# A change to a kernel

A Trainium2 kernel in raw Bass. Each change is traced through the code before it is run; then its result is given, and at the end why.

## The inputs

From the reference program:

~~~python
D_MODEL = 1024
BATCH = 1
SEQ = 256
DEPTH = 1
N_HEADS = 8
N_KV_HEADS = 2
HEAD_DIM = 64
WINDOW = 128
BLOCK = 128
ATTN_Q = N_HEADS * HEAD_DIM
ATTN_KV = N_KV_HEADS * HEAD_DIM
N_BUCKETS = 32
MAX_EXACT = N_BUCKETS // 2
MAX_DISTANCE = 128
GM_WIDTH = 512
GM_GROUPS = 4
GM_GROUP_DIM = GM_WIDTH // GM_GROUPS
GM_CHUNK = 128
IN_WIDTH = ATTN_Q + 2 * ATTN_KV + 2 * GM_WIDTH + 2 * D_MODEL
N_GROUPS = 4
EXPERTS_PER_GROUP = 8
N_EXPERTS = N_GROUPS * EXPERTS_PER_GROUP
TOP_K = 2
D_EXPERT = 512
MOE_BLOCK = 128
EPS = 1e-6
NEG = -1e30
DEPTH_2 = 2
CHUNK = 64
CONV_CH = 512
CONV_WIDTH = 3
GLA_HEADS = 4
GLA_DK = 64
GLA_DV = 128
GLA_KW = GLA_HEADS * GLA_DK
GLA_VW = GLA_HEADS * GLA_DV
GATE_RANK = 16
GATE_NORMALIZER = 16.0
GATE_LOG_MIN = -1.0
MIX_WIDTH = CONV_CH + GLA_VW
IN_WIDTH_2 = 3 * CONV_CH + 2 * GLA_KW + 2 * GLA_VW + GATE_RANK
D_FF = 2816
N_EXPERTS_2 = 8
D_FF_EXPERT = 2816
N_DENSE = (DEPTH_2 + 1) // 2
N_MOE = DEPTH_2 // 2
LN_EPS = 1e-5
RMS_EPS = 1e-6
def setup_inputs(seed=0):
    out = dict(first_inputs(seed))
    for name, value in second_inputs(seed + 1).items():
        if name != "x":
            out[name + "_2"] = value
    return out
def setup_inputs(seed=0):
    import zlib
    import numpy as np
    out = dict(_drawn_inputs(seed))
    spreads = {}
    factors = {'sinks': 4.456,
     'gm_ln_g': 3.038,
     'gm_ln_b': 2.764,
     'b_router_g': 8.0,
     'b_router_e': 3.885,
     'gk_b_2': 7.548,
     'gla_norm_w_2': 5.591}
    for name, (base, spread) in spreads.items():
        noise = np.random.default_rng([zlib.crc32(name.encode()), seed]).standard_normal(out[name].shape)
        drawn = base * np.exp(spread * noise) if base else spread * noise
        out[name] = jnp.asarray(drawn.astype(out[name].dtype))
    for name, factor in factors.items():
        out[name] = (out[name] * factor).astype(out[name].dtype)
    return out
~~~

## The kernel

This version passes the check below. Parts that the changes do not touch are left out, as marked.

~~~python
from contextlib import ExitStack
import math
import numpy as np
import concourse.bass as bass
from concourse import mybir
F32 = mybir.dt.float32
I32 = mybir.dt.int32
ALU = mybir.AluOpType
ACT = mybir.ActivationFunctionType
AX = mybir.AxisListType.X
P = 128
HALF = 64
D = 1024
KD = D // P
T = 256
TT = T // P
CH = 512
SLOTS = 6
SLOT = KD * CH
FU = 256
HEADS, HD, GROUP_HEADS = 8, 64, 4
QUAD = 4
ATTN_SCALE = HD ** -0.5
BUCKETS, MAX_EXACT, MAX_DISTANCE = 32, 16, 128
# ... lines 25 to 29 left out
F1 = 512
NE2 = 8
# ... lines 32 to 48 stand in the diff
GK_DIV, GK_MIN = 16.0, -1.0
ALPHA = 4.0 ** 0.25
# ... lines 51 to 58 left out
    return [float(n[np.argmax(bucket >= b)]) for b in range(1, BUCKETS)]
class Count:
# ... lines 61 to 66 stand in the diff
    def freed_by(self, i):
# ... lines 68 to 74 stand in the diff
            self.summed.append(i)
        return s, self.loads[s], (self.freed_by(i - SLOTS) if i >= SLOTS else None)
    def loop(self, n, body):
        base, loads = self.seq, list(self.loads)
        per = 16 * (body // SLOTS)
# ... lines 80 to 86 stand in the diff
    with ExitStack() as ctx:
        def sb(name, shape, dt=F32):
            return ctx.enter_context(nc.sbuf_tensor(name, shape, dt))
        def sem(name):
            return ctx.enter_context(nc.semaphore(name))
        ring = sb("ring", [P, SLOTS, SLOT])
        x = sb("x", [P, TT, D])
        hT = sb("hT", [P, KD, T])
# ... lines 95 to 98 left out
        ident = sb("ident", [P, P])
# ... lines 100 to 121 left out
        stat = sb("stat", [P, 128])
# ... lines 123 to 129 left out
        gate_col = sb("gate_col", [P, KD])
# ... lines 131 to 192 left out
        silu_g = view(0, 2, 2 * T)
        hid = view(1024, 2, 4 * T)
        h_tok = view(3072, TT, D)
        xT = view(5120, KD, SL)
        y_slot = view(6144, D)
        pick = view(7168, TT, SL)
# ... lines 199 to 204 stand in the diff
        ps = ctx.enter_context(nc.psum_tensor("ps", [P, 8, CH], F32))
# ... lines 206 to 216 stand in the diff
              for ph in ("moe1", "ffn", "moe2")]
        ada_step, ada_cols, cleared = (sem(s) for s in ("ada_step", "ada_cols", "cleared"))
        x_summed, x_done, x_gained = sem("x_summed"), sem("x_done"), sem("x_gained")
        x_stats, tile_ready = sem("x_stats"), sem("tile_ready")
        ada_full = [sem(f"ada_full{i}") for i in range(2)]
        got_x, got_vec, got_pos, got_spatial, got_router, got_rows = (
            sem(s) for s in ("got_x", "got_vec", "got_pos", "got_spatial", "got_router", "got_rows"))
        got_layer, got_gains = sem("got_layer"), sem("got_gains")
        stored = sem("stored")
        consts_step, first_consts, masks_ready, consts_ready = (
            sem(s) for s in ("consts_step", "first_consts", "masks_ready", "consts_ready"))
# ... lines 228 to 235 left out
        S = {s: Count(sem(s)) for s in names}
        H = {s: c.sem for s, c in S.items()}
        silu_c, exps_done, sink_exp, gk_e, gk_l, router_exp = (
            sem(s) for s in ("silu_c", "exps_done", "sink_exp", "gk_e", "gk_l", "router_exp"))
# ... lines 240 to 242 left out
        def slot(s, kt, cols):
            return ring[:, s, 0:kt * cols].rearrange("p (k n) -> p k n", k=kt)
        MOE1_SEQ = ADA_CHUNKS + 8 + 4 + 9
# ... lines 246 to 258 stand in the diff
        A_GV = 4 + 2 + 4 + 16
        A_GB = A_GV + 2 * ADA_CHUNKS - 8 - 8
        A_FIRST = 2 + 12 + 2 + 4 + 2 * ADA_CHUNKS - len(SUMMED) + 16
# ... lines 262 to 265 left out
        def _(sp):
            r = Ring()
            def load(parts, summed=False):
                s, _, free = r.take(len(parts), summed)
# ... lines 270 to 287 left out
            def expert_cols(w, e, c0, n):
                return w[bass.ds(e, 1), :, c0:c0 + n].rearrange("o (k p) n -> p (o k) n", p=P)
            def expert_spans(w, e):
                return w[bass.ds(e, 1), :, :].rearrange("o (p k) n -> p (o k) n", p=P)
            def expert_rows(w, e, c0, n):
                return w[bass.ds(e, 1), c0:c0 + n, :].rearrange("o (k p) n -> p (o k) n", p=P)
# ... lines 294 to 325 left out
            for layer in range(2):
# ... lines 327 to 330 left out
                if layer == 0:
# ... lines 332 to 334 left out
                    def load_chunk(c):
                        if c < 2:
                            sp.wait_ge(H["mix_ready"], 2)
                        else:
                            sp.wait_ge(ada_step, KD * (c - 1))
# ... lines 340 to 347 left out
                            load_chunk(2 * u - 1)
# ... lines 349 to 389 stand in the diff
            sp.wait_ge(stored, 16 * TT)
        @block.gpsimd
        def _(pool):
# ... lines 393 to 435 left out
            const(pool.affine_select(out=chunk_tril[:, :], in_=chunk_tril[:, :], compare_op=ALU.is_ge, fill=0.0,
                                     base=-1, pattern=[[-1, P]], channel_multiplier=1))
# ... lines 438 to 445 left out
            def clear(layer):
# ... lines 447 to 456 stand in the diff
                    pool.dma_start(rowB[:, i, :], v.partition_broadcast(P)).then_inc(got_rows, 16)
            clear(0)
# ... lines 459 to 464 left out
        def _(act):
            def load(dst, src, s):
                act.dma_start(dst, src, allow_slow_non_contiguous=True).then_inc(s, 16)
# ... lines 468 to 559 left out
            def dense_silu(q, i, per):
                for j in range(per):
                    act.wait_ge(q["gate_full"], i * per + (j + 1))
                    act.activation(silu_g[:, j % 2, :], ps[:, 4, :], ACT.Silu).then_inc(q["silu_done"], 1)
# ... lines 564 to 577 left out
            def second_experts():
                q = PH[2]
# ... lines 580 to 596 stand in the diff
                        bank = group()
                        dst, src = h_tok[:, t, half * CH:(half + 1) * CH], ps[:, bank, :]
                        if spans:
                            q = CH // KD
                            dst = h_tok[:, t, :].rearrange("p (k q) -> p q k", k=KD)[:, half * q:(half + 1) * q, :]
                            src = src.rearrange("p (q k) -> p q k", k=KD)
                        act.activation(dst, src, ACT.Copy).then_inc(a_free, 1)
# ... lines 604 to 650 left out
        def _(dve):
            nv, nf = [0], [0]
            def step(ins, name="dve_step", wait=True):
                c = S[name]
                c.n += 1
                ins.then_inc(c.sem, 1)
                if wait:
                    dve.wait_ge(c.sem, c.n)
                return ins
# ... lines 660 to 861 left out
            def stats(v, t, i):
                at = 84 + 12 * t + 6 * i
                return dve.bn_stats(stat[:, at:at + 6], v[:, t, i * 512:(i + 1) * 512])
# ... lines 865 to 1001 left out
            step(dve.tensor_tensor(chosen_by[:, :, 0:NE1], first, second, ALU.add), "chosen_ready", wait=False)
# ... lines 1003 to 1008 left out
            step(dve.tensor_tensor(first, first, w1.unsqueeze(2).to_broadcast([P, 2, NE1]), ALU.mult))
# ... lines 1010 to 1017 stand in the diff
                place = slot_of[:, :, 0:ne]
                step(dve.tensor_scalar(place, ps[:, b, 0:2 * ne].rearrange("p (a b) -> p a b", a=2), 1.0, None, ALU.add))
# ... lines 1020 to 1025 left out
            dve.wait_ge(cleared, 3)
# ... lines 1027 to 1041 left out
            def dense_product(q, i, per, j, unit, h):
                dve.wait_ge(q["silu_done"], i * per + (j + 1))
                dve.wait_ge(q["up_full"], i * per + (j + 1))
                dve.tensor_tensor(hid[:, unit % 2, h * 2 * T:(h + 1) * 2 * T], silu_g[:, j % 2, :], ps[:, 5, :], ALU.mult)\
                   .then_inc(q["hid_ready"], 1)
# ... lines 1047 to 1055 left out
            def weight_of(e):
                return lambda t: combine[:, t, bass.ds(e, 1)]
            def side(q, banks, i, k):
                dve.wait_ge(q["side_full"], i * len(banks) + (len(banks) + k + 1))
                return banks[k]
            def side_free(q, banks, ins, i, k):
                ins.then_inc(q["side_free"], 1)
                dve.wait_ge(q["side_free"], i * len(banks) + (len(banks) + k + 1))
# ... lines 1064 to 1073 left out
            def dispatched(q, banks, i, k, width):
                for c in range(2):
                    b = side(q, banks, i, k + c)
                    side_free(q, banks, dve.tensor_copy(xT[:, 4 * c:4 * c + 4, 0:width],
                                                        ps[:, b, 0:4 * width].rearrange("p (a b) -> p a b", a=4)), i, k + c)
# ... lines 1079 to 1088 left out
            def picked(q, banks, i, k, width):
                b = side(q, banks, i, k)
                side_free(q, banks, dve.tensor_copy(pickT[0:width, :, :], ps[0:width, b, 0:TT * P]
                                                    .rearrange("p (a b) -> p a b", a=TT)), i, k)
# ... lines 1093 to 1135 left out
            def gained_x():
# ... lines 1137 to 1148 left out
                    ins = dve.tensor_scalar(x[:, t, :], x[:, t, :], ALPHA, None, ALU.mult)
                    ins.then_inc(x_gained, 1)
# ... lines 1151 to 1157 stand in the diff
                    for t, place in enumerate(place_of(g)):
                        ins = dve.tensor_scalar(pick[:, t, 0:cap], iota[:, 0:cap], place, None, ALU.is_equal)
                    ins.then_inc(q["pick_ready"], 1)
                def build_pickw(g):
                    for t, place in enumerate(place_of(g)):
# ... lines 1163 to 1212 stand in the diff
                        ins = stats(x, t, half)
                ins.then_inc(x_stats, 1)
# ... lines 1215 to 1230 left out
            for layer in range(2):
# ... lines 1232 to 1367 left out
                else:
# ... lines 1369 to 1383 left out
                    step(dve.tensor_tensor(r2(160, 8), r2(160, 8), w1.unsqueeze(2).to_broadcast([P, 2, 8]), ALU.mult))
# ... lines 1385 to 1391 stand in the diff
                    dve.wait_ge(x_stats, 1)
# ... lines 1393 to 1407 left out
        def _(pe):
# ... lines 1409 to 1426 left out
            def free(n=1, to=ring_free):
                assert not owed[0]
                owed[0], owed_to[0] = n, to
# ... lines 1430 to 1741 left out
            def first_all(q, at):
# ... lines 1743 to 1749 left out
                pe.wait_ge(q["side_free"], 4)
                with pe.Fori(0, NE1 // 2) as i:
# ... lines 1752 to 1757 left out
                    dense_down(q, w, F1, i, per, 0, 0, True, True).then_inc(ring_free, 1)
                    w = slot(full_at(at, i, 5), F1 // P, D)
# ... lines 1760 to 1782 stand in the diff
                used = same[-1] + n if same else max(j for j in range(k, n) if banks[j] == banks[k])
                pe.wait_ge(q["side_free"], i * n + (used + 1))
                return banks[k]
            def dispatch(q, banks, i, k, picks, width):
                pe.wait_ge(q["pick_ready"], picks)
# ... lines 1788 to 1804 left out
            def combine_(q, banks, i, k, width):
                for c in range(4):
                    t, half = c // 2, c % 2
                    mm(ps[:, side(q, banks, i, k + c), :], pickT[0:width, t, :], y_slot[0:width, half * CH:(half + 1) * CH],
                       start=True, stop=True).then_inc(q["side_full"], 1)
            def weights_turned(q, banks, i, k, width):
                bank = side(q, banks, i, k)
                for t in range(TT):
                    last = tr(ps[0:width, bank, t * P:(t + 1) * P], pickw[:, t, 0:width], ident[:, :])
                last.then_inc(q["side_full"], 1)
# ... lines 1815 to 1831 left out
            def first_slots(q, at, cap):
                width, kf = EPG1 * cap, F1 // P
                first_dispatch(q, SIDE1, 5, width)
                with pe.Fori(0, NE1 // 2) as i:
# ... lines 1836 to 1846 left out
                    rows = [full_at(at, i, 4), full_at(at, i, 5)]
                    pe.wait_ge(q["hid_ready"], i * 2 + 2)
# ... lines 1849 to 1854 left out
                    last.then_inc(ring_free, 2)
                pe.wait_ge(q["y_free"], NE1 // 2 + 1)
# ... lines 1857 to 1937 stand in the diff
                pe.wait_ge(a_free, na[0])
# ... lines 1939 to 2152 left out
~~~

## The check

Each version is built for the chip and then run in the instruction-level simulator with its race detector on. The run must end, and the outputs must be finite and agree with the reference within bounds. A version can fail by a data race, a semaphore race, a deadlock, NaN or inf, wrong values, a read of memory that it has not written, or a refusal by the build. The simulator fills memory that was never written with NaN and refuses most reads of bytes that still belong to an earlier tile.

## Change 1, to the kernel above

~~~diff
--- before.py
+++ after.py
@@ -32,17 +32,22 @@
 F2 = 2816
 W2 = [min(CH, F2 - c) for c in range(0, F2, CH)]
 S2 = F2 // FU
-UNITS = F2 // CH
-TAIL = F2 - UNITS * CH
-PIECES = 4
-FREES = 2 * PIECES + 1
+FH = F2 // 2
+TH = FH // P
+KQ = KD // 2
+QUARTER = KQ * FH
+BANK_TILES = 6
+PER_HALF = 4 * KQ + TH
+def used_by(n, k):
+    first = isinstance(n, int) and n == 0
+    return n * PER_HALF + (k + 1 - (0 if first else TH))
 SL = 128
 CAP1, CAP2 = 64, 80
 EPG1, EPG2 = SL // CAP1, SL // CAP2
 ADA_CHUNKS = 6 * D // CH
 SIDE1 = (0, 1, 2, 3, 0, 1, 2)
-SIDE2 = (0, 1, 2, 3, 0, 1, 2, 3, 0)
-UP_BANKS = (7, 3)
+SIDE2 = (6, 7, 6, 7, 6, 7, 6, 7, 6)
+GATE_BANK, UP_BANK, Y_BANK = 0, 2, 4
 SUMMED = [(0, c) for c in range(4, ADA_CHUNKS)] + [(1, c) for c in range(4)]
 PARTS = 4
 GH, DK, DV, CK = 4, 64, 128, 64
@@ -61,6 +66,7 @@
     def __init__(self, sem):
         self.sem, self.n = sem, 0
 class Ring:
+    FIRST = 2
     def __init__(self):
         self.seq, self.loads = 0, [0] * SLOTS
         self.summed = []
@@ -68,7 +74,7 @@
         mine = i in self.summed
         return mine, sum((k in self.summed) == mine for k in range(i + 1))
     def take(self, dmas, summed=False):
-        i, s = self.seq, self.seq % SLOTS
+        i, s = self.seq, (self.seq + self.FIRST) % SLOTS
         self.seq += 1
         self.loads[s] += 16 * dmas
         if summed:
@@ -80,7 +86,7 @@
         self.seq += n * body
         self.loads = [v + per * n for v in self.loads]
         def at(r, j):
-            s = (base + j) % SLOTS
+            s = (base + j + self.FIRST) % SLOTS
             return s, r * per + (loads[s] + 16 * (j // SLOTS + 1)), r * body + (base + j - SLOTS + 1 - len(self.summed))
         return at
 def build(nc, a, out):
@@ -199,6 +205,10 @@
         pickw = view(7424, TT, SL)
         pickT = view(7680, TT, P)
         yT = view(7936, KD, CAP2)
+        gated2 = view(0, TH * CAP2)
+        hid2 = view(1024, TH * CAP2)
+        x_rows = view(2048, KQ, CAP2)
+        gate_sum, up_sum, dense_hid = view(0, TH, T), view(5120, TH, T), view(8576, TH, T)
         ada_w = view(3072, 2, KD, CH)
         ada_part = view(11264, 2, CH)
         first_part = view(3072, PARTS, CH)
@@ -206,11 +216,13 @@
         ring_full = [sem(f"ring_full{i}") for i in range(SLOTS)]
         ring_free = sem("ring_free")
         part_step, part_read = sem("part_step"), sem("part_read")
-        gate_piece = [sem(f"gate_piece{i}") for i in range(PIECES)]
-        up_block = sem("up_block")
-        down_piece = [sem(f"down_piece{i}") for i in range(PIECES)]
-        tail_full = {n: sem(f"tail_{n}") for n in ("gate", "up", "down")}
-        unit_free, tail_free = sem("unit_free"), sem("tail_free")
+        gate_row = [sem(f"gate_row{k}") for k in range(KQ)]
+        up_row = [sem(f"up_row{k}") for k in range(KQ)]
+        down_row = [sem(f"down_row{f}") for f in range(TH)]
+        piece_used = sem("piece_used")
+        gate_clear, y_clear = sem("gate_clear"), sem("y_clear")
+        rows_ready = sem("rows_ready")
+        sum_full, sum_free = sem("sum_full"), sem("sum_free")
         v_full, v_free, a_full, a_free = sem("v_full"), sem("v_free"), sem("a_full"), sem("a_free")
         PH = [{n: sem(f"{n}_{ph}") for n in ("gate_full", "up_full", "silu_done", "hid_ready", "y_free", "y_full",
                                              "side_full", "side_free", "pick_ready")}
@@ -246,13 +258,18 @@
         MOE1_FREE = MOE1_SEQ - len(SUMMED)
         FFN_SEQ = MOE1_SEQ + 3 * NE1 + 3 + 8
         MOE2_SEQ = FFN_SEQ + 3 * len(W2) + 8
-        def moe2_slot(j):
-            return (MOE2_SEQ + j) % SLOTS
-        gate_w, up_w = slot(moe2_slot(0), KD, CH), slot(moe2_slot(1), KD, CH)
-        down_w = slot(moe2_slot(2), CH // P, D)
-        tail_gate_w = ring[:, moe2_slot(3), 0:KD * TAIL].rearrange("p (k n) -> p k n", k=KD)
-        tail_up_w = ring[:, moe2_slot(3), KD * TAIL:2 * KD * TAIL].rearrange("p (k n) -> p k n", k=KD)
-        tail_down_w = slot(moe2_slot(4), TAIL // P, D)
+        flat = ring[:, :, :].rearrange("p s n -> p (s n)")
+        GATE_AT, UP_AT, DOWN_AT = 0, QUARTER, 2 * QUARTER
+        held_gate = flat[:, GATE_AT:UP_AT].rearrange("p (k n) -> p k n", k=KQ)
+        held_up = flat[:, UP_AT:DOWN_AT].rearrange("p (k n) -> p k n", k=KQ)
+        held_down = flat[:, DOWN_AT:DOWN_AT + TH * D].rearrange("p (f n) -> p f n", f=TH)
+        START = None
+        def side_op(i, k):
+            return k - 2 if i is START else i * len(SIDE2) + (k - 4) if not isinstance(i, int) or i else \
+                {2: 2, 3: 3, 8: 4}[k]
+        def bank_spans(cap):
+            return [(f * cap, min(BANK_TILES, TH - f) * cap) for f in range(0, TH, BANK_TILES)]
+        dense_spans = [(f, min(f + 2, TH)) for f in range(0, TH, 2)]
         C_IN2 = [(1536, 2048), (0, 512), (2048, 2560), (512, 1024), (1024, 1536), (2560, 3072)]
         SPREAD_GROUP = [2 + i + 2 * (i >= 8) for i in range(16)]
         ROWS_LN2 = 32 + 16 + 4 * 32 - 32
@@ -349,41 +366,44 @@
                     load_ffn_down(len(W2) - 1)
                     load_chunk(10)
                     load_chunk(11)
-            assert r.seq == MOE2_SEQ
+            assert r.seq == MOE2_SEQ and (MOE2_SEQ + r.FIRST) % SLOTS == 0
             wg, wu, wd = a["moe_w_gate_2"][0], a["moe_w_up_2"][0], a["moe_w_down_2"][0]
-            KP = KD // PIECES
-            def load_unit(e, c0, waits):
-                gate, up, down = expert_cols(wg, e, c0, CH), expert_cols(wu, e, c0, CH), expert_rows(wd, e, c0, CH)
-                for p in range(PIECES):
-                    sp.wait_ge(*waits(p))
-                    sp.dma_start(gate_w[:, KP * p:KP * (p + 1), :], gate[:, KP * p:KP * (p + 1), :])\
-                      .then_inc(gate_piece[p], 16)
-                sp.wait_ge(*waits(PIECES))
-                for p in range(PIECES):
-                    sp.dma_start(up_w[:, KP * p:KP * (p + 1), :], up[:, KP * p:KP * (p + 1), :])\
-                      .then_inc(up_block, 16)
-                for f in range(PIECES):
-                    sp.wait_ge(*waits(PIECES + 1 + f))
-                    sp.dma_start(down_w[:, f:f + 1, :], down[:, f:f + 1, :]).then_inc(down_piece[f], 16)
-            def load_tail(e, waits):
-                c0 = UNITS * CH
-                sp.wait_ge(*waits[0])
-                sp.dma_start(tail_gate_w, expert_cols(wg, e, c0, TAIL)).then_inc(tail_full["gate"], 16)
-                sp.wait_ge(*waits[1])
-                sp.dma_start(tail_up_w, expert_cols(wu, e, c0, TAIL)).then_inc(tail_full["up"], 16)
-                sp.wait_ge(*waits[2])
-                sp.dma_start(tail_down_w, expert_rows(wd, e, c0, TAIL)).then_inc(tail_full["down"], 16)
-            first = MOE2_SEQ - len(SUMMED) - SLOTS + 1
-            load_unit(0, 0, lambda j: (ring_free, first + max(0, j - PIECES + 1 if j <= PIECES else 2)))
-            load_tail(0, [(ring_free, first + 3), (ring_free, first + 3), (ring_free, first + 4)])
-            def more_units(e):
-                for u in range(1, UNITS):
-                    load_unit(e, u * CH, lambda j: (unit_free, e * (FREES * UNITS) + (FREES * (u - 1) + j + 1)))
-            more_units(0)
+            def left_by_ring(end):
+                sp.wait_ge(ring_free, MOE2_SEQ - len(SUMMED) - SLOTS + 1 + (end - 1) // SLOT)
+            def load_quarter(w, e, v, q, at, place, full, n):
+                for j in range(KQ):
+                    if n is None:
+                        left_by_ring(at + (j + 1) * FH)
+                    else:
+                        use = j + (at // QUARTER) * KQ
+                        sp.wait_ge(piece_used, used_by(n, use) if q else used_by(n - 1, 2 * KQ + use))
+                    sp.dma_start(place[:, j, :], expert_cols(w, e, v * FH, FH)[:, q * KQ + j, :]).then_inc(full[j], 16)
+            def load_quarters(e, v, q, n):
+                load_quarter(wg, e, v, q, GATE_AT, held_gate, gate_row, n)
+                load_quarter(wu, e, v, q, UP_AT, held_up, up_row, n)
+            def load_downs(e, v, n):
+                for f in range(TH):
+                    if n is None:
+                        left_by_ring(DOWN_AT + (f + 1) * D)
+                    else:
+                        sp.wait_ge(piece_used, used_by(n - 1, 4 * KQ + f))
+                    sp.dma_start(held_down[:, f, :], expert_rows(wd, e, v * FH, FH)[:, f, :]).then_inc(down_row[f], 16)
+            load_quarters(0, 0, 0, None)
+            load_downs(0, 0, None)
+            for place, full, w, first in ((held_gate, gate_row, wg, 0), (held_up, up_row, wu, KQ)):
+                for j in range(KQ):
+                    sp.wait_ge(piece_used, first + j + 1)
+                    sp.dma_start(place[:, j, :], expert_cols(w, 0, 0, FH)[:, KQ + j, :]).then_inc(full[j], 16)
+            for q in range(2):
+                load_quarters(0, 1, q, 1)
             with sp.Fori(1, NE2) as e:
-                load_unit(e, 0, lambda j: (unit_free, e * (FREES * UNITS) + (j + 1 - FREES)))
-                load_tail(e, [(tail_free, e * 2 - 1), (tail_free, e * 2), (PH[2]["y_full"], e)])
-                more_units(e)
+                load_quarters(e, 0, 0, e * 2)
+                load_downs(e - 1, 1, e * 2)
+                load_quarters(e, 0, 1, e * 2)
+                load_quarters(e, 1, 0, e * 2 + 1)
+                load_downs(e, 0, e * 2 + 1)
+                load_quarters(e, 1, 1, e * 2 + 1)
+            load_downs(NE2 - 1, 1, 2 * NE2)
             for t in range(TT):
                 sp.wait_ge(tile_ready, t + 1)
                 sp.dma_start(out[0][t * P:(t + 1) * P, :], x[:, t, :]).then_inc(stored, 16)
@@ -447,10 +467,9 @@
                 pool.wait_ge(H["hT_ready"], 2 + 4 * layer)
                 pool.wait_ge(a_free, A_HT[layer])
                 pool.memset(tok[:, :, :], 0.0).then_inc(cleared, 1)
-                pool.memset(y_slot, 0.0).then_inc(cleared, 1)
-                pool.memset(pickT, 0.0).then_inc(cleared, 1)
-                if layer:
-                    pool.memset(yT, 0.0).then_inc(cleared, 1)
+                if layer == 0:
+                    pool.memset(y_slot, 0.0).then_inc(cleared, 1)
+                    pool.memset(pickT, 0.0).then_inc(cleared, 1)
             def load_rows(n, one, two):
                 pool.wait_ge(H["rows_used"], n)
                 for i, v in enumerate((one, two)):
@@ -580,17 +599,39 @@
                 act.wait_ge(H["fits_ready"], 2)
                 flag = act.value_load(fits[0:1, 1:2], min_val=0, max_val=1)
                 with act.If(flag == 1):
-                    with act.Fori(0, NE2) as i:
-                        with act.Fori(0, UNITS) as u:
-                            act.wait_ge(q["gate_full"], i * (UNITS + 1) + u + 1)
-                            act.activation(silu_g[:, 0, 0:CH // P * CAP2], ps[:, 6, 0:CH // P * CAP2], ACT.Silu)\
-                               .then_inc(q["silu_done"], 1)
-                        act.wait_ge(q["gate_full"], i * (UNITS + 1) + (UNITS + 1))
-                        act.activation(silu_g[:, 0, 0:TAIL // P * CAP2], ps[:, 6, 0:TAIL // P * CAP2], ACT.Silu)\
-                           .then_inc(q["silu_done"], 1)
+                    def silu(used):
+                        act.wait_ge(piece_used, used)
+                        for b, (at, n) in enumerate(bank_spans(CAP2)):
+                            ins = act.activation(gated2[:, at:at + n], ps[:, GATE_BANK + b, 0:n], ACT.Silu)
+                        ins.then_inc(q["silu_done"], 1)
+                    def next_rows(c, up_used):
+                        for k in range(KQ):
+                            act.wait_ge(piece_used, up_used + k)
+                            act.activation(x_rows[:, k, :], xT[:, c * KQ + k, 0:CAP2], ACT.Copy).then_inc(rows_ready, 1)
+                    def new_rows(i):
+                        act.wait_ge(q["side_free"], side_op(i, 2) + 1)
+                        act.activation(x_rows, xT[:, 0:KQ, 0:CAP2], ACT.Copy).then_inc(rows_ready, KQ)
+                        act.wait_ge(q["side_free"], side_op(i, 3) + 1)
+                    new_rows(START)
+                    next_rows(1, KQ + 1)
+                    silu(3 * KQ)
+                    next_rows(0, 3 * KQ + 1)
+                    next_rows(1, used_by(1, KQ))
+                    silu(used_by(1, 3 * KQ - 1))
+                    new_rows(0)
+                    with act.Fori(1, NE2) as i:
+                        next_rows(1, used_by(i * 2, KQ))
+                        silu(used_by(i * 2, 3 * KQ - 1))
+                        next_rows(0, used_by(i * 2, 3 * KQ))
+                        next_rows(1, used_by(i * 2 + 1, KQ))
+                        silu(used_by(i * 2 + 1, 3 * KQ - 1))
+                        new_rows(i)
                 with act.Else():
-                    with act.Fori(0, NE2) as i:
-                        dense_silu(q, i, S2)
+                    def silu_all(n):
+                        act.wait_ge(sum_free, n * (4 * len(dense_spans)) + 4 * len(dense_spans))
+                        act.activation(gate_sum, gate_sum, ACT.Silu).then_inc(q["silu_done"], 1)
+                    with act.Fori(0, 2 * NE2) as n:
+                        silu_all(n)
             def tokens(spans):
                 for t in range(TT):
                     for half in range(2):
@@ -1010,8 +1051,6 @@
             step(dve.tensor_tensor(second, second, w2.unsqueeze(2).to_broadcast([P, 2, NE1]), ALU.mult))
             step(dve.tensor_tensor(combine[:, :, 0:NE1], first, second, ALU.add))
             def slots(layer, ne, cap, extra):
-                if layer:
-                    step(dve.memset(ps[:, 4:6, 0:4 * CAP2], 0.0), wait=False)
                 b = group()
                 step(dve.memset(slot_of[:, :, ne:ne + extra], -1.0), wait=False)
                 step(dve.memset(combine[:, :, ne:ne + extra], 0.0))
@@ -1151,7 +1190,6 @@
                 dve.wait_ge(x_gained, 3 * TT)
                 dve.memset(stat[:, 124:125], 0.0).then_inc(H["rows_used"], 1)
             def second_slots(q, cap):
-                halves = 2 * UNITS + 1
                 def place_of(g):
                     return [slot_of[:, t, bass.ds(g, 1)] for t in range(TT)]
                 def build_pick(g):
@@ -1163,50 +1201,133 @@
                         ins = dve.tensor_scalar(pickw[:, t, 0:cap], iota[:, 0:cap], place, combine[:, t, bass.ds(g, 1)],
                                                 ALU.is_equal, ALU.mult)
                     ins.then_inc(q["pick_ready"], 1)
-                def product(unit, part, c0, n, bank):
-                    dve.wait_ge(q["silu_done"], unit)
-                    dve.wait_ge(q["up_full"], part)
-                    dve.tensor_tensor(hid[:, 0, c0:c0 + n], silu_g[:, 0, c0:c0 + n], ps[:, bank, c0:c0 + n], ALU.mult)\
-                       .then_inc(q["hid_ready"], 1)
+                def clear(bank, done):
+                    for b, (_, n) in enumerate(bank_spans(cap)):
+                        ins = dve.memset(ps[:, bank + b, 0:n], 0.0)
+                    ins.then_inc(done, 1)
+                def gates_taken(n):
+                    dve.wait_ge(q["silu_done"], n + 1)
+                    clear(GATE_BANK, gate_clear)
+                def product(used):
+                    dve.wait_ge(piece_used, used)
+                    for b, (at, n) in enumerate(bank_spans(cap)):
+                        dve.tensor_tensor(hid2[:, at:at + n], gated2[:, at:at + n], ps[:, UP_BANK + b, 0:n], ALU.mult)\
+                           .then_inc(q["hid_ready"], 1)
+                def up_taken(n):
+                    dve.wait_ge(q["hid_ready"], n * 2 + 2)
+                    clear(UP_BANK, q["up_full"])
+                def y_taken(i):
+                    for half in range(2):
+                        ks = slice(4 * half, 4 * half + 4)
+                        ins = dve.tensor_tensor(yT[:, ks, :], ps[:, Y_BANK + half, 0:4 * cap]
+                                                .rearrange("p (a b) -> p a b", a=4),
+                                                gate_col[:, ks].unsqueeze(2).to_broadcast([P, 4, cap]), ALU.mult)
+                    ins.then_inc(q["y_free"], 1)
+                    dve.wait_ge(q["y_free"], i + 1)
+                def clear_y():
+                    dve.memset(ps[:, Y_BANK:Y_BANK + 2, 0:4 * cap], 0.0).then_inc(y_clear, 1)
+                def taken(ins, n):
+                    ins.then_inc(q["side_free"], 1)
+                    dve.wait_ge(q["side_free"], n)
                 def slotted(i):
                     for half in range(2):
-                        b = side(q, SIDE2, i, half)
-                        side_free(q, SIDE2, dve.tensor_copy(y_slot[0:cap, half * CH:(half + 1) * CH], ps[0:cap, b, :]),
-                                  i, half)
+                        n = side_op(i, half) + 1
+                        dve.wait_ge(q["side_full"], n)
+                        taken(dve.tensor_copy(y_slot[0:cap, half * CH:(half + 1) * CH], ps[0:cap, SIDE2[half], :]), n)
+                def moved(i, cs=(0, 1)):
+                    for c in cs:
+                        n = side_op(i, 2 + c) + 1
+                        dve.wait_ge(q["side_full"], n)
+                        taken(dve.tensor_copy(xT[:, 4 * c:4 * c + 4, 0:cap], ps[:, SIDE2[2 + c], 0:4 * cap]
+                                              .rearrange("p (a b) -> p a b", a=4)), n)
+                def added(i, c, first, last=False):
+                    n = side_op(i, first + c) + 1
+                    t, half = c // 2, c % 2
+                    dve.wait_ge(q["side_full"], n)
+                    dst = x[:, t, half * CH:(half + 1) * CH]
+                    taken(dve.tensor_tensor(dst, dst, ps[:, SIDE2[first + c], :], ALU.add), n)
+                    if last:
+                        ins = stats(x, t, half)
+                        if c == 3:
+                            ins.then_inc(x_stats, 1)
+                def weighted(i):
+                    n = side_op(i, 8) + 1
+                    dve.wait_ge(q["side_full"], n)
+                    taken(dve.tensor_copy(pickT[0:cap, :, :], ps[0:cap, SIDE2[8], 0:TT * P]
+                                          .rearrange("p (a b) -> p a b", a=TT)), n)
                 build_pick(0)
                 build_pickw(0)
-                dve.memset(stat[:, 126:127], 0.0).then_inc(q["side_free"], 7)
-                dispatched(q, SIDE2, -1, 7, cap)
-                dve.memset(stat[:, 127:128], 0.0).then_inc(q["y_free"], 1)
+                moved(START, (0,))
+                clear(GATE_BANK, gate_clear)
+                moved(START, (1,))
+                clear(UP_BANK, q["up_full"])
+                clear_y()
                 gained_x()
-                with dve.Fori(0, NE2) as i:
+                build_pick(1)
+                gates_taken(0)
+                product(4 * KQ)
+                up_taken(0)
+                gates_taken(1)
+                moved(0)
+                product(used_by(1, PER_HALF - 1))
+                up_taken(1)
+                weighted(0)
+                build_pickw(1)
+                with dve.Fori(1, NE2) as i:
                     build_pick(i + 1)
-                    with dve.Fori(0, UNITS) as u:
-                        for h in range(2):
-                            product(i * (UNITS + 1) + u + 1, i * halves + u * 2 + (h + 1), h * 2 * cap, 2 * cap,
-                                    UP_BANKS[h])
+                    gates_taken(i * 2)
+                    product(used_by(i * 2, PER_HALF - 1))
+                    up_taken(i * 2)
+                    y_taken(i - 1)
+                    clear_y()
+                    gates_taken(i * 2 + 1)
                     slotted(i)
-                    product(i * (UNITS + 1) + (UNITS + 1), i * halves + halves, 0, TAIL // P * cap, UP_BANKS[0])
-                    combined(q, SIDE2, i, 2)
-                    picked(q, SIDE2, i, 6, cap)
+                    moved(i)
+                    product(used_by(i * 2 + 1, PER_HALF - 1))
+                    up_taken(i * 2 + 1)
+                    for c in range(4):
+                        added(i, c, 4)
+                    weighted(i)
                     build_pickw(i + 1)
-                    dispatched(q, SIDE2, i, 7, cap)
-                    dve.wait_ge(q["y_full"], i + 1)
-                    for half in range(2):
-                        ks = slice(4 * half, 4 * half + 4)
-                        ins = dve.tensor_tensor(yT[:, ks, :], ps[:, 4 + half, 0:4 * cap].rearrange("p (a b) -> p a b", a=4),
-                                                gate_col[:, ks].unsqueeze(2).to_broadcast([P, 4, cap]), ALU.mult)
-                    ins.then_inc(q["y_free"], 1)
-                    dve.wait_ge(q["y_free"], i * 2 + 2)
-                    dve.memset(ps[:, 4:6, 0:4 * cap], 0.0).then_inc(q["y_free"], 1)
+                dve.wait_ge(piece_used, used_by(2 * NE2, PER_HALF - 1 - 4 * KQ))
+                y_taken(NE2 - 1)
                 slotted(NE2)
-                combined(q, SIDE2, NE2, 2, True)
+                for c in range(4):
+                    added(NE2, c, 2, True)
             def second_all(q):
                 gained_x()
-                with dve.Fori(0, NE2) as i:
-                    for j in range(S2):
-                        dense_product(q, i, S2, j, j // 2, j % 2)
-                    dense_sum(q, (q["y_full"], i + 1), i, weight_of(i))
+                def summed(rows, n, kk, which):
+                    for j, (lo, hi) in enumerate(dense_spans):
+                        k = (2 * kk + which) * len(dense_spans) + j
+                        dve.wait_ge(sum_full, n * (4 * len(dense_spans)) + (k + 1))
+                        src = ps[:, 4 + which, 0:(hi - lo) * T].rearrange("p (a b) -> p a b", b=T)
+                        if kk == 0:
+                            ins = dve.tensor_copy(rows[:, lo:hi, :], src)
+                        else:
+                            ins = dve.tensor_tensor(rows[:, lo:hi, :], rows[:, lo:hi, :], src, ALU.add)
+                        ins.then_inc(sum_free, 1)
+                        dve.wait_ge(sum_free, n * (4 * len(dense_spans)) + (k + 1))
+                def half_in(n):
+                    for kk in range(2):
+                        summed(gate_sum, n, kk, 0)
+                        summed(up_sum, n, kk, 1)
+                    dve.wait_ge(q["silu_done"], n + 1)
+                def half_product(n):
+                    dve.tensor_tensor(dense_hid, gate_sum, up_sum, ALU.mult).then_inc(q["hid_ready"], 1)
+                    dve.wait_ge(q["hid_ready"], n + 1)
+                half_in(0)
+                half_product(0)
+                half_in(1)
+                dve.wait_ge(piece_used, used_by(1, PER_HALF - 1))
+                half_product(1)
+                with dve.Fori(1, NE2) as i:
+                    half_in(i * 2)
+                    dense_sum(q, (piece_used, used_by(i * 2, PER_HALF - 1)), i - 1, weight_of(i - 1))
+                    half_product(i * 2)
+                    half_in(i * 2 + 1)
+                    dve.wait_ge(piece_used, used_by(i * 2 + 1, PER_HALF - 1))
+                    half_product(i * 2 + 1)
+                dense_sum(q, (piece_used, used_by(2 * NE2, PER_HALF - 1 - 4 * KQ)), NE2 - 1, weight_of(NE2 - 1))
                 gated_tok(q, NE2, x_done)
                 for t in range(TT):
                     for half in range(2):
@@ -1385,7 +1506,7 @@
                     step(dve.tensor_tensor(r2(176, 8), r2(176, 8), w2.unsqueeze(2).to_broadcast([P, 2, 8]), ALU.mult))
                     step(dve.tensor_tensor(combine[:, :, 0:8], r2(160, 8), r2(176, 8), ALU.add))
                     slots(1, NE2, CAP2, EPG2)
-                    dve.wait_ge(cleared, 7)
+                    dve.wait_ge(cleared, 4)
                     step(dve.memset(stat[:, 120:121], 0.0), "mix_ready")
                     S["rows_used"].n += 1
                     second_experts()
@@ -1760,23 +1881,44 @@
                     pe.wait_ge(q["y_free"], i * 2 + 1)
                     dense_down(q, w, F1, i, per, 2, 1, True, True).then_inc(ring_free, 1)
                 pe.wait_ge(q["y_free"], NE1)
-            def unit_ready(sems, n, dmas=1):
-                for s in sems:
-                    pe.wait_ge(s, n * (16 * dmas) + 16 * dmas)
             def second_all(q):
-                with pe.Fori(0, NE2) as i:
-                    for u in range(UNITS):
-                        unit_ready(gate_piece, i * UNITS + u)
-                        unit_ready([up_block], i * UNITS + u, PIECES)
-                        dense_in(q, gate_w, up_w, CH, i, S2, 2 * u)
-                        free(PIECES + 1, unit_free)
-                        unit_ready(down_piece, i * UNITS + u)
-                        dense_down(q, down_w, CH, i, S2, 2 * u, u, u == 0, False).then_inc(unit_free, PIECES)
-                    unit_ready([tail_full["gate"], tail_full["up"]], i)
-                    dense_in(q, tail_gate_w, tail_up_w, TAIL, i, S2, 2 * UNITS)
-                    free(2, tail_free)
-                    unit_ready([tail_full["down"]], i)
-                    dense_down(q, tail_down_w, TAIL, i, S2, 2 * UNITS, UNITS, False, True).then_inc(q["y_full"], 1)
+                def part_in(n, kk):
+                    for which, (w, full) in enumerate(((held_gate, gate_row), (held_up, up_row))):
+                        for k in range(KQ):
+                            pe.wait_ge(full[k], n * 32 + 16 * (kk + 1))
+                        for j, (lo, hi) in enumerate(dense_spans):
+                            at = n * (4 * len(dense_spans)) + ((2 * kk + which) * len(dense_spans) + j)
+                            if not isinstance(at, int) or at:
+                                pe.wait_ge(sum_free, at)
+                            for f in range(lo, hi):
+                                for k in range(KQ):
+                                    last = mm(ps[:, 4 + which, (f - lo) * T:(f - lo + 1) * T], w[:, k, f * P:(f + 1) * P],
+                                              hT[:, kk * KQ + k, :], start=(k == 0), stop=(k == KQ - 1))
+                            last.then_inc(sum_full, 1)
+                        free(KQ, piece_used)
+                def half_in(n):
+                    part_in(n, 0)
+                    part_in(n, 1)
+                def half_down(n, opens):
+                    pe.wait_ge(q["hid_ready"], n)
+                    for f in range(TH):
+                        pe.wait_ge(down_row[f], n * 16)
+                        for t in range(TT):
+                            for half in range(2):
+                                last = mm(ps[:, 2 * t + half, :], dense_hid[:, f, t * P:(t + 1) * P],
+                                          held_down[:, f, half * CH:(half + 1) * CH],
+                                          start=(opens and f == 0), stop=(not opens and f == TH - 1))
+                        last.then_inc(piece_used, 1)
+                half_in(0)
+                half_in(1)
+                half_down(1, True)
+                with pe.Fori(1, NE2) as i:
+                    half_in(i * 2)
+                    half_down(i * 2, False)
+                    half_in(i * 2 + 1)
+                    pe.wait_ge(q["y_free"], i)
+                    half_down(i * 2 + 1, True)
+                half_down(2 * NE2, False)
                 pe.wait_ge(q["y_free"], NE2)
             def side(q, banks, i, k):
                 n, same = len(banks), [j for j in range(k) if banks[j] == banks[k]]
@@ -1857,81 +1999,85 @@
                 combine_(q, SIDE1, NE1 // 2, 0, width)
                 pe.wait_ge(q["side_free"], 7 * (NE1 // 2 + 1) + 4)
             def second_slots(q, cap):
-                halves = 2 * UNITS + 1
-                def by_rows(n, k):
-                    for f in range(CH // P):
-                        for c in range(2):
-                            last = mm(ps[c * HALF:(c + 1) * HALF, 6, f * cap:(f + 1) * cap],
-                                      gate_w[:, k, f * P + c * HALF:f * P + (c + 1) * HALF], xT[:, k, 0:cap],
-                                      start=(k == 0 and f == 0), stop=(k == KD - 1),
-                                      skip_group_check=True)
+                def quarter(w, full, n, kk, bank):
+                    for k in range(KQ):
+                        pe.wait_ge(rows_ready, n * (2 * KQ) + (kk * KQ + (k + 1)))
+                        pe.wait_ge(full[k], n * 32 + (kk * 16 + 16))
+                        for f in range(TH):
+                            at = f % BANK_TILES * cap
+                            for c in range(2):
+                                last = mm(ps[c * HALF:(c + 1) * HALF, bank + f // BANK_TILES, at:at + cap],
+                                          w[:, k, f * P + c * HALF:f * P + (c + 1) * HALF], x_rows[:, k, :],
+                                          start=False, stop=(k == KQ - 1), skip_group_check=True)
+                        last.then_inc(piece_used, 1)
                     return last
-                def by_tiles(w, bank, tiles):
-                    for f in tiles:
-                        for k in range(KD):
+                def half_in(n):
+                    with pe.Fori(0, 2) as kk:
+                        pe.wait_ge(gate_clear, n + 1)
+                        quarter(held_gate, gate_row, n, kk, GATE_BANK)
+                        pe.wait_ge(q["up_full"], n + 1)
+                        quarter(held_up, up_row, n, kk, UP_BANK)
+                def half_down(n, y_cleared):
+                    pe.wait_ge(y_clear, y_cleared)
+                    for f in range(TH):
+                        pe.wait_ge(down_row[f], n * 16)
+                        if f % BANK_TILES == 0:
+                            pe.wait_ge(q["hid_ready"], n * 2 + (f // BANK_TILES - 1))
+                        for dt in range(KD):
                             for c in range(2):
-                                last = mm(ps[c * HALF:(c + 1) * HALF, bank, f * cap:(f + 1) * cap],
-                                          w[:, k, f * P + c * HALF:f * P + (c + 1) * HALF], xT[:, k, 0:cap],
-                                          start=(k == 0), stop=(k == KD - 1))
-                    return last
-                def down(w, f, stop):
-                    for dt in range(KD):
-                        for c in range(2):
-                            last = mm(ps[c * HALF:(c + 1) * HALF, 4 + dt // 4, (dt % 4) * cap:(dt % 4 + 1) * cap],
-                                      w[:, f, dt * P + c * HALF:dt * P + (c + 1) * HALF],
-                                      hid[:, 0, f * cap:(f + 1) * cap], start=False, stop=stop, skip_group_check=True)
-                    return last
-                def unit(i, u):
-                    n = i * UNITS + u
-                    pe.wait_ge(q["side_free"], i * 9 + 9)
-                    for p in range(PIECES):
-                        unit_ready([gate_piece[p]], n)
-                        for k in range(KD // PIECES * p, KD // PIECES * (p + 1)):
-                            last = by_rows(n, k)
-                        last.then_inc(unit_free if p < PIECES - 1 else q["gate_full"], 1)
-                    free(1, unit_free)
-                    unit_ready([up_block], n, PIECES)
-                    for h in range(2):
-                        by_tiles(up_w, UP_BANKS[h], (2 * h, 2 * h + 1)).then_inc(q["up_full"], 1)
-                    free(1, unit_free)
-                    pe.wait_ge(q["y_free"], i * 2 + 1)
-                    for f in range(PIECES):
-                        unit_ready([down_piece[f]], n)
-                        if f % 2 == 0:
-                            pe.wait_ge(q["hid_ready"], i * halves + u * 2 + (f // 2 + 1))
-                        down(down_w, f, False).then_inc(unit_free, 1)
+                                last = mm(ps[c * HALF:(c + 1) * HALF, Y_BANK + dt // 4, (dt % 4) * cap:(dt % 4 + 1) * cap],
+                                          held_down[:, f, dt * P + c * HALF:dt * P + (c + 1) * HALF],
+                                          hid2[:, f * cap:(f + 1) * cap], start=False, stop=(f == TH - 1),
+                                          skip_group_check=True)
+                        last.then_inc(piece_used, 1)
                 def turned(i):
-                    pe.wait_ge(q["y_free"], i * 2 + 1)
+                    pe.wait_ge(q["y_free"], i)
+                    pe.wait_ge(q["side_free"], side_op(i, 0))
                     for half in range(2):
-                        bank = side(q, SIDE2, i, half)
                         for j in range(4):
-                            last = tr(ps[0:cap, bank, j * P:(j + 1) * P], yT[:, 4 * half + j, :], ident[:, :])
+                            last = tr(ps[0:cap, SIDE2[half], j * P:(j + 1) * P], yT[:, 4 * half + j, :], ident[:, :])
                         last.then_inc(q["side_full"], 1)
-                first_dispatch(q, SIDE2, 7, cap)
-                with pe.Fori(0, NE2) as i:
-                    with pe.Fori(0, UNITS) as u:
-                        unit(i, u)
-                    unit_ready([tail_full["gate"]], i)
-                    by_tiles(tail_gate_w, 6, range(TAIL // P)).then_inc(q["gate_full"], 1)
-                    free(1, tail_free)
+                def dispatch_to(i, picks):
+                    pe.wait_ge(q["pick_ready"], picks)
+                    for c in range(2):
+                        if i is not START:
+                            pe.wait_ge(q["side_free"], side_op(i, 2 + c) - 1)
+                        for kt in range(4):
+                            for t in range(TT):
+                                last = mm(ps[:, SIDE2[2 + c], kt * cap:(kt + 1) * cap],
+                                          h_tok[:, t, (4 * c + kt) * P:(4 * c + kt + 1) * P], pick[:, t, 0:cap],
+                                          start=(t == 0), stop=(t == TT - 1))
+                        last.then_inc(q["side_full"], 1)
+                def combined(i, first):
+                    for c in range(4):
+                        pe.wait_ge(q["side_free"], side_op(i, first + c) - (0 if first + c == 2 else 1))
+                        t, half = c // 2, c % 2
+                        mm(ps[:, SIDE2[first + c], :], pickT[0:cap, t, :], y_slot[0:cap, half * CH:(half + 1) * CH],
+                           start=True, stop=True).then_inc(q["side_full"], 1)
+                def weights(i):
+                    pe.wait_ge(q["side_free"], side_op(i, 8) - 1)
+                    pe.wait_ge(q["pick_ready"], i * 2 + 2)
+                    for t in range(TT):
+                        last = tr(ps[0:cap, SIDE2[8], t * P:(t + 1) * P], pickw[:, t, 0:cap], ident[:, :])
+                    last.then_inc(q["side_full"], 1)
+                dispatch_to(START, 1)
+                half_in(0)
+                half_in(1)
+                half_down(1, 1)
+                dispatch_to(0, 3)
+                weights(0)
+                with pe.Fori(1, NE2) as i:
+                    with pe.Fori(0, 2) as v:
+                        half_in(i * 2 + v)
+                        half_down(i * 2 + v, i + v)
                     turned(i)
-                    unit_ready([tail_full["up"]], i)
-                    by_tiles(tail_up_w, UP_BANKS[0], range(TAIL // P)).then_inc(q["up_full"], 1)
-                    pe.wait_ge(q["side_free"], i * 9 + 11)
-                    combine_(q, SIDE2, i, 2, cap)
-                    free(1, tail_free)
-                    pe.wait_ge(q["pick_ready"], i * 2 + 2)
-                    weights_turned(q, SIDE2, i, 6, cap)
-                    dispatch(q, SIDE2, i, 7, i * 2 + 3, cap)
-                    unit_ready([tail_full["down"]], i)
-                    pe.wait_ge(q["hid_ready"], i * halves + halves)
-                    for f in range(TAIL // P):
-                        last = down(tail_down_w, f, f == TAIL // P - 1)
-                    last.then_inc(q["y_full"], 1)
+                    dispatch_to(i, i * 2 + 3)
+                    combined(i, 4)
+                    weights(i)
+                half_down(2 * NE2, NE2)
                 turned(NE2)
-                pe.wait_ge(q["side_free"], 9 * NE2 + 11)
-                combine_(q, SIDE2, NE2, 2, cap)
-                pe.wait_ge(q["side_free"], 9 * (NE2 + 1) + 6)
+                combined(NE2, 2)
+                pe.wait_ge(q["side_free"], side_op(NE2, 5) + 1)
             def settled():
                 assert not owed[0]
                 pe.wait_ge(v_free, nv[0])
~~~

### Trace

1. Hunks in order.
- Constants: FH = 1408, TH = 11, KQ = 4, QUARTER = 5632, PER_HALF = 27, `used_by`; banks gate 0-1, up 2-3, y 4-5, side 6-7.
- `Ring.FIRST = 2` rotates ring slots in `take` and `loop`.
- New views gated2, hid2, x_rows, gate_sum, up_sum, dense_hid; new semaphores replace the piece and tail ones.
- `flat`/`held_*` replace the slot-based weights; `side_op`, `bank_spans` and `dense_spans` are new.
- SP loads half-experts by row; Pool drops three layer-1 memsets, and the `cleared` wait goes from 7 to 4.
- ACT gains x_rows copies and two-bank silu, and a dense silu over gate_sum. DVE and PE `second_slots`/`second_all` are rewritten; the bank 4-5 memset leaves `slots`.

2. Ring. MOE1_SEQ = 12+8+4+9 = 33, FFN_SEQ = 33+96+3+8 = 140, MOE2_SEQ = 140+18+8 = 166. (166+2) % 6 = 0, so the assert holds. `held_down` ends at 11264+11264 = 22528, below 24576. len(SUMMED) = 12, so `left_by_ring` asks for 149 + slot; slot 0 was last held by load 160, whose free is number 160-12+1 = 149. The last down row lies in slot 5 and asks for 154 = 166-12, all of them. A piece across two slots waits for the later one. Closed by `(end - 1) // SLOT`.

3. `used_by`. PE order is in(0), in(1), down(1), in(2), down(2) and so on. Counts: in(0) 1-16, in(1) 17-32, down(1) 33-43, in(2) 44-59. used_by(1,0) = 27+1-11 = 17, used_by(1,26) = 43, used_by(2,0) = 44; the last is used_by(16,10) = 432 = 16*16 + 16*11. Runtime n takes the TH branch and is never 0. Consistent.

4. SP. Half 0 second quarter waits 1-4 and 5-8, the first quarter's uses. Half 1 first quarter waits used_by(0,8+use) = 9-16, second 17-24. At e = 1: quarter waits used_by(1,8..15) = 25-32, downs used_by(1,16+f) = 33-43, next quarter used_by(2,use) = 44-51. Trailing downs wait 411-421, which down(15) gives. Totals: gate_row 16*32 = 512 and down_row 16*16 = 256 match the last PE waits, `n * 32 + (kk * 16 + 16)` at n = 15 and `n * 16` at n = 16. Can two DMAs share one semaphore in flight? Each reload waits for a matmul that waited for the previous load, so no; the Trainium skill's warning on shared DMA semaphores is met. Each SP wait names PE work that needs only earlier loads.

5. x_rows. `new_rows(START)` waits side_free 1 and gives rows_ready 4. `next_rows(1, 5)` overwrites row k at piece_used 5+k, when gate and up have both used it; rows_ready becomes 5-8, which PE's kk = 1 waits for. `next_rows(0, 13)` serves half 1, `next_rows(1, 21)` its second quarter. `new_rows(0)` overwrites at side_free 3: that follows dispatch_to(0), behind half_down(1) on PE, so the uses numbered 29-32 are past. Does DVE overwrite xT while ACT reads it? ACT's last read raises rows_ready, PE waits on that before the dispatch, and DVE waits on side_full. Ordered.

6. Gate and up banks. Initial clears give gate_clear = up_full = 1. silu(12) is the end of gate kk = 1; gates_taken(0) gives 2, needed by in(1). product(16) then up_taken(0) gives up_full 2. In the loop, product(2i) waits used_by(2i,26), so half_down(2i) has read hid2 before it is rewritten. Can silu(n) overwrite gated2 before product(n-1) read it? Gate kk = 1 of half n follows up kk = 0, which waited up_full n+1, which follows hid_ready 2n. Closed. A bank holds 6*80 = 480 columns or 400, under 512.

7. Accumulation with start=False. The DVE zeroes every column used before the matmuls, and nothing uses start=True in banks 0-5 on this path. The Trainium skill on PSUM says a zero seed is right whether the bits are set or clear on trn2. DVE clears and ACT reads are separated by silu_done, DVE and PE by the clear semaphores.

8. Y banks. down(1) needs y_clear 1; down(2) finishes expert 0, used_by(2,26) lets y_taken(0) and then clear_y give 2, which down(3) needs as i+v = 2. Last: y_clear 8 for down(16), y_taken(7) waits 432. `turned(i)` waits y_free i. The yT rewrite follows slotted(i), so PE is done with it.

9. Side operations. START 0,1; zero 2,3,4; i = 1 gives 5-13; i = 2 starts at 14; i = 8 gives 68-73. PE and DVE take them in the same order. Bank reuse: op 2 (bank 6) waits 1, op 4 waits 3, op 5 waits 5, op 7 waits 6, op 9 waits 8, op 13 waits 12; each covers the preceding user of its bank. The first combined read needs slotted 5,6, and op 9's wait of 8 covers that. At NE2, op 70 waits 70, covering slotted too.

10. pick_ready: pick(0) 1, pickw(0) 2, pick(1) 3, pickw(1) 4, then 2i+3 and 2i+4. Dispatch uses 1, 3, 2i+3; weights use 2i+2. Combined(i) runs with pickT of expert i-1 before weighted(i) replaces it. Index 8 exists, as EPG2 = 1 column is filled with -1.

11. Removed memsets. y_slot[0:80], pickT[0:80] and yT are each wholly written before their first read, by slotted(1), weighted(0) and y_taken(0). Pool counts are 3 in layer 0 and 1 in layer 1, so 4 is right.

12. A deadlock in the crossed order? DVE's slotted(i) precedes product(2i+1), while PE runs turned(i) right after down(2i+1), which needs only product(2i) and clear_y, both earlier on DVE. combined(i,4) needs side_free, and DVE reaches `added` after product and up_taken, neither waiting on later PE work. No cycle.

13. Dense branch. dense_spans has 6 entries, 24 per half; sum_free and sum_full match. `free(KQ, piece_used)` is owed to the next matmul. After in(1) the owed four are paid by down(1), whose wait hid_ready 1 needs only half_product(0). Up kk = 0's four are paid by gate kk = 1, whose load needs 1-4, already paid by up. dense_hid rewrites wait 43, then used_by(2i,26) and used_by(2i+1,26). silu in place waits all 24 sums, and DVE then waits silu_done. In the loop banks 0-3 open with start=True only after y_free i; `dense_sum` is left out. Views 0-2816, 5120-7936 and 8576-11392 do not overlap.

14. Left out: where PE waits for h_tok before the START dispatch (`settled` shows an a_free wait), the total of semaphores (11 more), and the other users of the scratch beyond 8576. None shows a fault in the printed lines.

15. Weighing. No printed count, bank or order fails. The riskiest new access is ACT's overwrite of x_rows under running matmuls, closed by `act.wait_ge(piece_used, up_used + k)`. The forecast is a pass, with some doubt over the unseen lines.

Verdict before the run: it passes the check (chance of passing: 77 in 100).

### Result

The version passed the check. It also gave the right result on a Trainium2 chip.

## Why change 1 passed

A near version failed with a data race:

~~~text
PsumBankConflict: PSUM bank conflict (core 0): DVE WRITE(ps) and the earlier PE WRITE(ps) both use PSUM bank 0, partitions 0-31, and nothing orders them: the earlier instruction is PE instruction #6996 and engine DVE is only synchronized with PE instructions through #6991.
Prior Instruction I-7316 :  PE Matmult out=[dt.float32@ps_set:[[4096, 128], [1, 512]]] in=[dt.float32@ident_set:[[128, 128], [0, 4], [1, 128]], dt.float32@ident_set:[[128, 128], [1, 128]]] start_tensor_calc=True stop_tensor_calc=True tile_size=(128, 128) tile_position=(0, 0) 
Current Instruction I-3303 : DVE Memset out=[dt.float32@ps_set:[[4096, 128], [1, 480]]] mode=Const constant=0 
~~~

From that version to this one:

~~~diff
--- before.py
+++ after.py
@@ -1235,6 +1235,6 @@
                         dve.wait_ge(q["side_full"], n)
                         taken(dve.tensor_copy(y_slot[0:cap, half * CH:(half + 1) * CH], ps[0:cap, SIDE2[half], :]), n)
-                def moved(i):
-                    for c in range(2):
+                def moved(i, cs=(0, 1)):
+                    for c in cs:
                         n = side_op(i, 2 + c) + 1
                         dve.wait_ge(q["side_full"], n)
@@ -1258,6 +1258,7 @@
                 build_pick(0)
                 build_pickw(0)
+                moved(START, (0,))
                 clear(GATE_BANK, gate_clear)
-                moved(START)
+                moved(START, (1,))
                 clear(UP_BANK, q["up_full"])
                 clear_y()
@@ -2012,6 +2013,6 @@
                     return last
                 def half_in(n):
-                    pe.wait_ge(gate_clear, n + 1)
                     with pe.Fori(0, 2) as kk:
+                        pe.wait_ge(gate_clear, n + 1)
                         quarter(held_gate, gate_row, n, kk, GATE_BANK)
                         pe.wait_ge(q["up_full"], n + 1)
@@ -2067,5 +2068,4 @@
                 weights(0)
                 with pe.Fori(1, NE2) as i:
-                    pe.wait_ge(q["side_free"], side_op(i, 0) - 1)
                     with pe.Fori(0, 2) as v:
                         half_in(i * 2 + v)
~~~

The easiest break was DVE's first memset of gate bank 0 at the start of `second_slots`. PE work issued earlier may still be writing that bank.

Here `moved(START, (0,))` runs before `clear(GATE_BANK, gate_clear)`. It waits `side_full` 1, which the last matmul of the first half of `dispatch_to(START, 1)` increments. The Trainium skill states that matmuls start and complete in program order, so every earlier PE write has finished by then. `moved(START, (1,))` then stands before the clears of the up and y banks.

The near version cleared first and called `moved(START)` afterwards. Its message names the pair: the Memset of 480 columns, matching the first `bank_spans(80)` entry of 6*80, and a 512-column identity Matmult, PE #6996, in bank 0. DVE was synchronized only through #6991. The lines issuing that Matmult are not printed.

The deciding rule is that two engines need an order on one bank and quadrant. The PSUM skill page states it and the message reports it.

Later clears are guarded: gate by `silu_done`, up by `hid_ready`, and y by `piece_used` followed by `y_free`. The cause of the near failure does not rest on the moved `gate_clear` wait or on the removed `side_free` wait.

The trace in hindsight. The forecast was right. No printed count is false. The recounts agree: slot 0 freed at 149, `used_by` up to 432, side operations 5-13 and 68-73, `cleared` 4, 11 more semaphores.

The accounting in steps 4 to 9 carried the verdict, but step 6 took "Initial clears give gate_clear = up_full = 1" without asking which PE writes preceded them, so the riskiest point was never closed. Step 7's "nothing uses start=True in banks 0-5 on this path" rested on printed lines only; the message shows a Matmult with `start_tensor_calc=True` in bank 0 before the clear, from an unprinted place. Its "DVE and PE by the clear semaphores" covers one direction only: they hold PE until DVE has cleared, not DVE until earlier PE writes are finished, and the near version had the same semaphores and raced.

Step 13 on `dense_sum` and step 14 rested on left-out lines. The pass settles step 14's doubts for the path the inputs take, which the 480-column Memset in the message shows to be `second_slots`; the dense path is not shown to have run.

To carry over. When a DVE memset takes over a PSUM bank at the start of a phase, check that something which orders DVE behind the last PE matmul into that bank precedes it, such as a wait on that matmul or on a later PE matmul, so that earlier matmuls into that bank, printed or not, are finished.
